# A change to a kernel

A Trainium2 kernel in raw Bass. Each change is traced through the code before it is run; then its result is given, and at the end why.

## The inputs

From the reference program:

~~~python
D_MODEL = 1024
BATCH = 1
SEQ = 256
DEPTH = 2
NORM_EPS = 1e-6
N_MOD = 6
Q_BLOCK = 128
NEG_INF = -1e30
SSD_HEADS = 16
SSD_HEAD_DIM = 64
SSD_INNER = SSD_HEADS * SSD_HEAD_DIM
SSD_STATE = 128
SSD_GROUPS = 2
SSD_CONV = 4
SSD_CONV_CH = SSD_INNER + 2 * SSD_GROUPS * SSD_STATE
SSD_CHUNK = 128
MLA_HEADS = 8
MLA_Q_RANK = 384
MLA_KV_RANK = 256
MLA_NOPE = 64
MLA_ROPE = 32
MLA_V = 64
ROPE_THETA = 10000.0
GLA_HEADS = 4
GLA_DK = 128
GLA_DV = 256
GLA_GATE_RANK = 16
GLA_GATE_NORM = 16.0
GLA_CHUNK = 64
NSA_HEADS = 8
NSA_GROUPS = 2
NSA_HEAD_DIM = 64
NSA_CMP_BLOCK = 32
NSA_CMP_STRIDE = 16
NSA_CMP_HIDDEN = 256
NSA_SEL_BLOCK = 64
NSA_N_SEL = 16
NSA_WINDOW = 512
NSA_FORCE = 1e4
FFN_HIDDEN = -(-8 * D_MODEL // (3 * 256)) * 256
L0_SIZES = (SSD_INNER, SSD_CONV_CH, SSD_HEADS, MLA_Q_RANK, MLA_KV_RANK, MLA_ROPE)
L0_IN = sum(L0_SIZES)
L0_CAT = SSD_INNER + MLA_HEADS * MLA_V
L1_IN = sum(L1_SIZES)
L1_CAT = GLA_HEADS * GLA_DV + NSA_HEADS * NSA_HEAD_DIM
DEPTH_2 = 1
def setup_inputs(seed=0):
    out = dict(first_inputs(seed))
    for name, value in second_inputs(seed + 1).items():
        if name != "x":
            out[name + "_2"] = value
    return out
def setup_inputs(seed=0):
    import zlib
    import numpy as np
    out = dict(_drawn_inputs(seed))
    spreads = {}
    factors = {'l0_conv_b': 5.803,
     'l0_d_skip': 2.888,
     'l0_q_a_norm_g': 8.0,
     'l0_kv_a_norm_g': 3.098,
     'l1_ada_b': 2.788,
     'l1_b_gk': 8.0,
     'l1_cmp_pos': 3.804,
     'norm_mix_g_2': 8.0,
     'gmlp_norm_g_2': 8.0,
     'norm_xa_g_2': 8.0,
     'norm_mem_g_2': 8.0,
     'norm_ffn_g_2': 47.104,
     'final_g_2': 32.277}
    for name, (base, spread) in spreads.items():
        noise = np.random.default_rng([zlib.crc32(name.encode()), seed]).standard_normal(out[name].shape)
        drawn = base * np.exp(spread * noise) if base else spread * noise
        out[name] = jnp.asarray(drawn.astype(out[name].dtype))
    for name, factor in factors.items():
        out[name] = (out[name] * factor).astype(out[name].dtype)
    return out
~~~

## The kernel

This version passes the check below. Parts that the changes do not touch are left out, as marked.

~~~python
from contextlib import ExitStack
import numpy as np
import concourse.bass as bass
from concourse import mybir
F32 = mybir.dt.float32
F32R = mybir.dt.float32r
I32 = mybir.dt.int32
U32 = mybir.dt.uint32
ALU = mybir.AluOpType
ACT = mybir.ActivationFunctionType
AX = mybir.AxisListType.X
T = 256
EPS = 1e-6
NEG = -1e30
LOG_SET = "natural_log_exp_and_others"
TWO_PI_INV = float(np.float32(1.0 / (2.0 * np.pi)))
MAGIC = 12582912.0
PI_A = 6.28125
PI_B = float(np.float32(2.0 * np.pi - 6.28125) - np.float32(2.0 * np.pi - 6.28125) % np.float32(2.0 ** -20))
PI_C = float(np.float32(2.0 * np.pi - 6.28125 - PI_B))
PI_SAFE = 3.1415925
NRAW = 3
SLOT = 2048
NBLK = 3
BLK = 1024
SLOT_HEAD = np.array([g * 4 + j for j in range(4) for g in range(2)])
PV = [("ada_b0", 48), ("ada_b1", 48), ("g_mix_pre0", 8), ("g_mix_post0", 8), ("g_ffn_pre0", 8), ("g_ffn_post0", 8),
      ("g_mix_pre1", 8), ("g_mix_post1", 8), ("g_ffn_pre1", 8), ("g_ffn_post1", 8), ("c", 8),
      ("conv_w", 48), ("conv_b", 12), ("dt_bias", 1), ("a_log", 1), ("d_skip", 8), ("ssm_g", 8),
      ("qa_g", 3), ("kva_g", 2), ("b_gk", 4), ("gla_g", 2), ("cmp_pos", 16), ("g_mix2", 8), ("g_xa2", 8),
      ("g_mem2", 8), ("g_ffn2", 8), ("g_final2", 8)]
KC = [("ident", 128), ("ones", 128), ("tri", 128), ("iota", 128), ("cneg", 128), ("eps", 1), ("one", 1),
      ("inv", 1), ("sgn", 1), ("j16", 16), ("ind", 8)]
NARENA = 26368
STAGES = ("pro", "proj0", "ssd", "mla", "ffn0", "mix1", "gla", "nsa", "ffn1", "mix2", "moba", "xa", "route", "gates",
          "experts")
LOADS = ("kc", "pv", "x", "rst128", "pos", *[f"ada{g}{h}" for g in range(4) for h in range(2)], "gk2", "lm", "rst64",
         "cmp_w2", "cbias", "cmask", "alibi", "cos2", "sin2", "gmlp_ws", "gmlp_bs0", "gmlp_bs1", "gmlp_g", "mem",
         "subkeys", *[f"back{q}" for q in range(1, 8)])
ALL, ROT, ACC = list(range(8)), [4, 5, 6, 7], [0, 1, 2, 3]
HALVES = list(range(16, 32)) + list(range(16))
LEVELS = (0, 32, 16, 8, 4, 2, 1)
FILLS = (2, 2, 2, 1, 1, 1, 2)
NPRE = 22
# ... lines 45 to 50 stand in the diff
def steps(i):
    n = STEP1 - STEP0
    return range((i - STEP0) * 64 // n, (i - STEP0 + 1) * 64 // n) if STEP0 <= i < STEP1 else range(0)
def offsets(spec):
    out, at = {}, 0
    for name, n in spec:
        out[name] = (at, n)
        at += n
    return out, at
class Counts:
    def __init__(self):
        self.of, self.first = {}, True
    def note(self, key, sem, n):
        if self.first:
            assert key not in self.of, key
            self.of[key] = (sem, n)
        assert self.of[key] == (sem, n), key
    def at(self, *key):
        return self.of.get(key, (None, 1)) if self.first else self.of[key]
class Done:
    def __init__(self, counts, sems):
        self.counts, self.sems = counts, sems
    def begin(self, stage):
        self.sem, self.n = self.sems[stage], 0
    def __call__(self, *keys):
        self.n += 1
        self.last = (self.sem, self.n)
        for key in keys:
            self.counts.note(key, *self.last)
        return self.sem, 1
    def mark(self, *key):
        self.counts.note(key, *self.last)
class Silent:
    def then_inc(self, sem, n):
        return self
    def wait_ge(self, sem, n):
        return self
    def issue(self, *args, **kw):
        return self
    matmul = transpose = activation = preload_act_table_set = tensor_tensor = tensor_scalar = issue
    scalar_tensor_tensor = tensor_copy = copy_predicated = tensor_reduce = reciprocal = tensor_tensor_scan = memset = issue
    stream_shuffle = max = max_index = match_replace = dma_start = issue
class Banks:
    def __init__(self, counts, tiles):
        self.counts, self.tiles, self.of = counts, tiles, {}
    def begin(self):
        self.turn, self.order, self.holds = 0, ALL, {}
    def take(self, e, *key):
        b = self.order[self.turn % len(self.order)]
        self.turn += 1
        self.hold(e, b, *key)
        return self.tiles[b]
    def hold(self, e, b, *key):
        if b in self.holds:
            e.wait_ge(*self.counts.at("out", *self.holds[b]))
        self.of[key], self.holds[b] = b, key
    def tile(self, *key):
        return self.tiles[self.of[key]] if key in self.of else self.tiles[0]
def weight_order():
    out = []
    def some(name, *which):
        out.extend((name, i) for i in which)
    def ffn(layer):
        for i in range(11):
            some(f"w_gate{layer}", i)
            some(f"w_up{layer}", i)
            if i:
                some(f"w_down{layer}", i - 1)
        some(f"w_down{layer}", 10)
    for name, n in (("w_low", 3), ("w_xbc", 6), ("w_z", 4), ("w_out0a", 1), ("w_qh", 2), ("w_kh", 2), ("w_kvv", 1)):
        some(name, *range(n))
    some("w_out0a", 1, 2, 3)
    some("w_out0b", 0, 1)
    ffn(0)
    for name, n in (("w_glr", 1), ("w_gqk", 4), ("w_gv", 4), ("w_gg", 4), ("w_ncd", 2), ("w_nq", 2), ("w_ngate", 1),
                    ("cmp_w1", 2), ("w_nks", 1)):
        some(name, *range(n))
    some("cmp_w1", 2, 3)
    for name, n in (("w_nvs", 1), ("w_out1a", 4), ("w_out1b", 2)):
        some(name, *range(n))
    ffn(1)
    for name, n in (("w_mqk", 4), ("w_gu", 2), ("w_gmv", 2), ("w_mv", 2), ("w_gab", 8), ("gmlp_proj", 2),
                    ("moba_proj", 2), ("w_out2", 4), ("xa_k", 2), ("xa_v", 1), ("xa_q", 2)):
        some(name, *range(n))
    some("xa_v", 1)
    some("xa_o", 0, 1)
    some("peer_q", *range(8))
    some("peer_down", *range(NST // 2))
    some("peer_up", *range(NST // 2))
    for i in range(NST // 2, 64):
        some("peer_down", i)
        some("peer_up", i)
    return out
WHOLE = ("w_qh", "w_kh", "w_kvv", "w_ngate", "cmp_w1")
class Weights:
    def __init__(self, counts, D, raw, whi, wlo, slots):
        self.counts, self.D, self.raw, self.whi, self.wlo, self.slots = counts, D, raw, whi, wlo, slots
        self.slabs = weight_order()
        self.slab_no = {key: n for n, key in enumerate(self.slabs)}
        self.blocks, self.block_no = [], {}
        def ahead(keys):
            for name, i in keys:
                for half in range(-(-D[name][i].shape[1] // BLK)):
                    self.block_no[name, i, half] = len(self.blocks)
                    self.blocks.append((name, i, half))
        order = [key for key in self.slabs if key[0] not in WHOLE]
        first = order.index(("peer_up", 0))
        ahead(order[:first])
        def half_slab(name, k):
            self.block_no[name, k // 2, k % 2] = len(self.blocks)
            self.blocks.append((name, k // 2, k % 2))
        for i in range(NST - 1):
            half_slab("peer_up", i)
        for i in range(NST, 128):
            half_slab("peer_down", i)
            half_slab("peer_up", i - 1)
        half_slab("peer_up", 127)
    def begin(self):
        self.at_pe, self.at_slab, self.at_hi, self.at_lo = -1, 0, 0, {"V": 0, "G": 0}
    def slab(self, n):
        name, i = self.slabs[n]
        k = n % NRAW
        return self.raw[:, k * SLOT:k * SLOT + self.D[name][i].shape[1]], (self.slots[k], 16 * (n // NRAW + 1))
    def last(self, name, i, width=128):
        at = i * width
        return self.block_no[name, at // SLOT, (at % SLOT) // BLK]
    def lo_engine(self, j):
# ... lines 178 to 184 stand in the diff
        w, ready = self.slab(self.slab_no[name, i])
        k = (j % NBLK) * BLK
        return w[:, half * BLK:half * BLK + cols], self.whi[:, k:k + cols], self.wlo[:, k:k + cols], ready
    def tile(self, e, name, i, width=128):
        at = i * width
        j = self.last(name, i, width)
        if j != self.at_pe:
            self.at_pe = j
            self.at_slab = max(self.at_slab, self.slab_no[self.blocks[j][:2]])
            e.wait_ge(*self.counts.at("lo", j))
        _, hi, lo, _ = self.parts(j)
        c = at % BLK
        return hi[:, c:c + width], lo[:, c:c + width], j if c + width == hi.shape[1] else None
    def whole(self, e, name, i):
        w, ready = self.slab(self.slab_no[name, i])
        self.at_slab = max(self.at_slab, self.slab_no[name, i])
        e.wait_ge(*ready)
        return w
    def due(self):
        return self.at_slab + 4
class Memory:
    def __init__(self, sb):
        self.arena, self.top = sb("arena", [128, NARENA]), 0
        self.raw = sb("raw", [128, NRAW * SLOT])
        self.whi, self.wlo = sb("whi", [128, NBLK * BLK], F32R), sb("wlo", [128, NBLK * BLK], F32R)
        hhi, hlo = sb("hhi", [128, 2048], F32R), sb("hlo", [128, 2048], F32R)
        chi, clo = sb("chi", [128, 2048], F32R), sb("clo", [128, 2048], F32R)
        self.pv_t, self.kc_t = sb("pv_t", [128, offsets(PV)[1]]), sb("kc_t", [128, offsets(KC)[1]])
        self.x_t, self.hT_t = sb("x_t", [128, 2048]), sb("hT_t", [128, 2048])
        self.mod_t, self.gs_t = sb("mod_t", [128, 96]), sb("gs_t", [128, 24])
        self.rs_t, self.small = sb("rs_t", [128, 1024]), sb("small", [128, 64])
        def tiles8(ap):
            return ap[:, :].rearrange("p (a t) -> p a t", a=8)
        self.hH, self.hL, self.cH, self.cL = tiles8(hhi), tiles8(hlo), tiles8(chi), tiles8(clo)
        self.hT = tiles8(self.hT_t)
        self.x, self.upd = (ap[:, :].rearrange("p (a c) -> p a c", a=2) for ap in (self.x_t, self.hT_t))
        self.rs4 = self.rs_t[:, :].rearrange("p (a t) -> p a t", a=4)
        self.silu_c, self.coef, self.gate_g = self.gs_t[:, 0:8], self.gs_t[:, 8:16], self.gs_t[:, 16:24]
        pvo, kco = offsets(PV)[0], offsets(KC)[0]
        def pv(name, i=0, n=None, rows=128):
            o, w = pvo[name]
            return self.pv_t[0:rows, o + i:o + i + (w if n is None else n)]
        def kc(name, i=0, n=None, rows=128):
            o, w = kco[name]
            return self.kc_t[0:rows, o + i:o + i + (w if n is None else n)]
        self.pv, self.kc = pv, kc
        self.ident, self.ones, self.tri, self.iota = kc("ident"), kc("ones"), kc("tri"), kc("iota")
        self.places()
    def alloc(self, n, *dims):
        ap = self.arena[:, self.top:self.top + n]
        self.top += n
        assert self.top <= NARENA, self.top
        if len(dims) == 2:
            return ap.rearrange("p (a b) -> p a b", a=dims[0])
        if len(dims) == 3:
            return ap.rearrange("p (a b c) -> p a b c", a=dims[0], b=dims[1])
        return ap
    def places(self):
        alloc = self.alloc
        self.tmp = alloc(2048, 8, T)
        self.junk = self.arena[:, 0:1024]
        self.diag = self.arena[:, 1024:1280].rearrange("p (a c) -> p a c", a=2)
        self.ada_acc, self.ada_ring = alloc(512), alloc(2048, 2, 1024)
        mark = self.top
        self.first_layer()
        self.top = mark
        self.act = alloc(1024, 4, T)
        self.top = mark
        self.second_layer()
        self.top = mark
        self.second_block()
        self.top = 0
        self.peer()
        self.top = 0
        self.top = 4096
        self.fin, self.rows_end = alloc(2048, 2, 1024), alloc(1024)
    def first_layer(self):
        alloc = self.alloc
        self.rst = alloc(T)[0:16, :]
        self.cosT, self.sinT = alloc(T), alloc(T)
# ... lines 265 to 278 left out
        self.xd, self.xdd, self.dec, self.st = alloc(2048, 2, 1024), alloc(1024), alloc(16), alloc(1024)
# ... lines 280 to 358 left out
def program(nc, D, out_dram):
    with ExitStack() as ctx:
# ... lines 361 to 370 left out
        V = Done(counts, {s: sem(f"vector_{s}") for s in STAGES})
        A = Done(counts, {s: sem(f"scalar_{s}") for s in STAGES})
        G = Done(counts, {s: sem(f"gpsimd_{s}") for s in STAGES})
# ... lines 374 to 381 left out
        net = Net(m, psum, pairs, counts, P, V, A, G, landed, ada_landed, spilled, kept, out_sent, W, banks, D, spill_dram,
# ... lines 383 to 402 left out
class Net:
    def __init__(self, m, psum, pairs, counts, P, V, A, G, landed, ada_landed, spilled, kept, out_sent, W, banks, D,
                 spill_dram, out):
        self.m, self.psum, self.pairs, self.at, self.P, self.V, self.A, self.G = m, psum, pairs, counts.at, P, V, A, G
# ... lines 407 to 497 left out
        for half in range(2):
# ... lines 499 to 574 left out
            for kt in range(nk // 128):
                e.wait_ge(*self.at("out", nm, "turn", h0, kt))
    def pe_heads(self, e, nm, qt, v_of, PT):
        self.pe_turned(e, nm, 8, 128 * (qt + 1))
        ps = self.banks.take(e, nm, "heads")
        for h in range(8):
            for kt in range(qt + 1):
                i = e.matmul(ps[64 * (h % 2):64 * (h % 2) + 64, (h // 2) * 128:(h // 2 + 1) * 128], v_of(h, kt),
                             PT[:, kt, h, :], start=kt == 0, stop=kt == qt, skip_group_check=True)
        i.then_inc(*self.P(("full", nm, "heads")))
    def pe_pro(self, e):
        m = self.m
        self.pe_norm(e, "mix0", m.x)
        for g in range(4):
            ps = self.banks.take(e, "mod", g)
            if g % 2:
                for k in range(8):
                    e.wait_ge(*self.at("scaled", g, k))
                    for j in range(4):
                        i = e.matmul(ps[:, j * 128:(j + 1) * 128], m.ada4[:, g, k // 2, (k % 2) * 512 + j * 128:
                                                                         (k % 2) * 512 + j * 128 + 128], m.ones,
                                     start=k == 0 and j == 0, stop=k == 7, skip_group_check=True)
            else:
                e.wait_ge(*self.at("summed", g))
                for j in range(4):
                    i = e.matmul(ps[:, j * 128:(j + 1) * 128], m.acc4[:, g, j * 128:(j + 1) * 128], m.ones, start=j == 0,
                                 stop=True, skip_group_check=True)
            i.then_inc(*self.P(("full", "mod", g)))
        self.P.mark("end", "pro", "P")
    def pe_proj0(self, e):
        m = self.m
        for i in range(3):
            self.pe_linear(e, "w_low", i, 8, 2, m.hH, m.hL, None if i else "mix0", eager=True)
        for i in range(6):
            self.pe_linear(e, "w_xbc", i, 8, 2, m.hH, m.hL)
            if i == 0:
                e.wait_ge(*self.at("low_squares"))
                self.pe_rstd(e, "qa", [range(0, 3)], m.tmp, lambda j: None)
                self.pe_rstd(e, "kva", [range(3, 5)], m.tmp, lambda j: None)
        e.wait_ge(*self.at("cs"))
        ps = self.banks.take(e, "dt_cs")
        for c in range(2):
            e.transpose(ps[:, 16 * c:16 * c + 16], m.dt[:, c * 128:(c + 1) * 128], m.kc("ident", 0, 16, 16))
            i = e.transpose(ps[:, 32 + 16 * c:48 + 16 * c], m.cs[:, c * 128:(c + 1) * 128], m.kc("ident", 0, 16, 16))
        i.then_inc(*self.P(("full", "dt_cs")))
    def pe_decays(self, e, h0):
        m = self.m
        ps = self.banks.take(e, "decay", h0)
        for i in range(2):
            t = e.matmul(ps[:, i * 256:(i + 1) * 256], bc(m.kc("ident", h0 + i, 1, 16), [16, 128]), m.cs, start=True,
                         stop=True, skip_group_check=True)
        t.then_inc(*self.P(("full", "decay", h0)))
    def pe_ssd(self, e):
        m = self.m
        for i in range(4):
            self.pe_linear(e, "w_z", i, 8, 2, m.hH, m.hL, eager=True)
            self.pe_decays(e, 4 * i)
            self.pe_decays(e, 4 * i + 2)
            if i < 2:
                e.wait_ge(*self.at("xc", 5))
                for j0 in range(0, 8, 4):
                    ps = self.banks.take(e, "xs", i, j0)
                    for j in range(4):
                        t = e.transpose(ps[:, j * 128:(j + 1) * 128], m.xc[:, j0 + j, i * 128:(i + 1) * 128], m.ident)
                    t.then_inc(*self.P(("full", "xs", i, j0)))
            elif i == 2:
                ps = self.banks.take(e, "b_tok")
                for g in range(2):
                    t = e.transpose(ps[:, g * 128:(g + 1) * 128], m.xc[:, 8 + g, 0:128], m.ident)
                t.then_inc(*self.P(("full", "b_tok")))
                ps = self.banks.take(e, "cb_scores")
                for c in range(2):
                    for g in range(2):
                        t = e.matmul(ps[:, (2 * c + g) * 128:(2 * c + g + 1) * 128], m.xc[:, 8 + g, c * 128:(c + 1) * 128],
                                     m.xc[:, 10 + g, c * 128:(c + 1) * 128], start=True, stop=True, skip_group_check=True)
                t.then_inc(*self.P(("full", "cb_scores")))
        e.wait_ge(*self.at("xdd"))
        e.wait_ge(*self.at("out", "b_tok"))
        for g in range(2):
            ps = self.banks.take(e, "state", g)
# ... lines 655 to 660 stand in the diff
            ps = self.banks.take(e, "y", i)
            for i2 in range(2):
                for hh in range(2):
                    h = 2 * (i + i2) + hh
                    o = ps[64 * hh:64 * hh + 64, i2 * 256:i2 * 256 + 256]
                    e.matmul(o[:, 0:128], m.xd[:, 0, 64 * h:64 * h + 64], m.E[:, 0, h, :], start=True, stop=True,
                             skip_group_check=True)
                    e.matmul(o[:, 128:256], m.xd[:, 1, 64 * h:64 * h + 64], m.E[:, 1, h, :], start=True, stop=False,
                             skip_group_check=True)
                    t = e.matmul(o[:, 128:256], m.st[:, 64 * h:64 * h + 64], m.cd[:, h, :], start=False, stop=True,
                                 skip_group_check=True)
            t.then_inc(*self.P(("full", "y", i)))
        self.P.mark("end", "ssd", "P")
    def pe_heads_in(self, e, name, i, kt, x, rows):
        w = self.W.whole(e, name, i).rearrange("p (k c) -> p k c", k=kt)
        for h0 in range(4 * i, 4 * i + 4, 2):
            ps = self.banks.take(e, name, h0)
            for h in (h0, h0 + 1):
                for k in range(kt):
                    t = e.matmul(ps[0:rows, (h - h0) * 256:(h - h0) * 256 + T], w[:, k, (h % 4) * rows:(h % 4 + 1) * rows],
                                 x[:, k, :], start=k == 0, stop=k == kt - 1, skip_group_check=True)
            keys = [("whole", name, i)] if h0 % 4 else []
            t.then_inc(*self.P(("full", name, h0), *keys))
    def pe_mla(self, e):
        m = self.m
        e.wait_ge(*self.at("low_normed"))
        for i in range(2):
            self.pe_heads_in(e, "w_qh", i, 3, m.qa, 96)
        self.pe_rstd(e, "ssm", [range(0, 4), range(4, 8)], m.tmp, lambda j: e.wait_ge(*self.at("y_square", j // 2 * 2)))
        for i in range(2):
            self.pe_heads_in(e, "w_kh", i, 2, m.kva, 64)
        w = self.W.whole(e, "w_kvv", 0).rearrange("p (k c) -> p k c", k=2)
        for tt in range(2):
            ps = self.banks.take(e, "w_kvv", tt)
            for k in range(2):
                t = e.matmul(ps[:, :], m.kva[:, k, tt * 128:(tt + 1) * 128], w[:, k, :], start=k == 0, stop=k == 1,
                             skip_group_check=True)
            keys = [("whole", "w_kvv", 0)] if tt else []
            t.then_inc(*self.P(("full", "w_kvv", tt), *keys))
        self.P.mark("mla_in", "P")
        self.banks.order = ROT
        e.wait_ge(*self.at("mla_rope"))
        e.wait_ge(*self.at("out", "w_kvv", 1))
        for qt in range(2):
            nk = 128 * (qt + 1)
            def score(out, h):
                return e.matmul(out, m.qn[0:96, h, qt * 128:(qt + 1) * 128], m.kn[0:96, h, 0:nk], start=True, stop=True,
                                skip_group_check=True)
            self.pe_scores(e, f"mla{qt}", 8, nk, score)
            self.pe_out(e, "w_out0a", range(4 * qt, 4 * qt + 4), m.cH, m.cL, qt == 0, False, "mix0_post", "ssm")
            self.pe_turn(e, f"mla{qt}", 8, nk, m.St0)
            self.pe_heads(e, f"mla{qt}", qt, lambda h, kt: m.vt0[:, kt, 64 * h:64 * h + 64], m.PT0)
        self.pe_gate_rows(e, "mix0_post", 0, 2, 0, 4)
        self.pe_heads_split(e, "mla")
        self.pe_out(e, "w_out0b", range(4), m.hH, m.hL, False, True, "mix0_post")
    def pe_heads_split(self, e, nm):
        for qt in range(2):
            e.wait_ge(*self.at("out", f"{nm}{qt}", "heads"))
    def pe_ffn0(self, e):
        self.pe_ffn(e, 0)
    def pe_ffn1(self, e):
        self.pe_ffn(e, 1)
    def pe_ffn(self, e, layer):
        m = self.m
        self.P.mark("end", f"mixer{layer}", "P")
        self.pe_norm(e, f"ffn{layer}", m.x)
        for i in range(11):
            self.pe_linear(e, f"w_gate{layer}", i, 8, 2, m.hH, m.hL, None if i else f"ffn{layer}")
            self.pe_linear(e, f"w_up{layer}", i, 8, 2, m.hH, m.hL)
            if i:
                self.pe_down(e, layer, i - 1)
        self.pe_gate_rows(e, f"ffn{layer}_post", layer, 5, *(() if layer else (1, 1)))
        self.pe_down(e, layer, 10)
    def pe_down(self, e, layer, i):
        m, nm = self.m, f"ffn{layer}_post"
        if i == 0:
            for b in ACC:
                self.banks.hold(e, b, nm, "acc", b)
        e.wait_ge(*self.at("hi", f"act{layer}", i))
        e.wait_ge(*self.at("lo", f"act{layer}", i))
# ... lines 741 to 745 left out
    def pe_mix1(self, e):
# ... lines 747 to 750 left out
        self.pe_linear(e, "w_glr", 0, 8, 1, m.hH, m.hL, "mix1")
        for i in range(4):
            self.pe_linear(e, "w_gqk", i, 8, 2, m.hH, m.hL)
            if i == 0:
                e.wait_ge(self.landed["gk2"], 16)
                e.wait_ge(*self.at("out", "w_glr", 0))
# ... lines 757 to 762 left out
    def pe_gla(self, e):
# ... lines 764 to 768 left out
        e.wait_ge(*self.at("out", "w_gqk", 3))
# ... lines 770 to 901 left out
    def pe_mix2(self, e):
# ... lines 903 to 906 left out
        for i in range(4):
            self.pe_linear(e, "w_mqk", i, 8, 2, m.hH, m.hL, None if i else "mix2")
# ... lines 909 to 925 left out
    def pe_moba(self, e):
# ... lines 927 to 947 left out
        for i in range(4):
            self.pe_linear(e, "gmlp_proj", i, 4, 2, m.cH[:, 4:8, :], m.cL[:, 4:8, :])
        self.P.mark("gates_read", "P")
        self.pe_heads_split(e, "moba")
        for i in range(4):
            self.pe_linear(e, "moba_proj", i, 4, 2, m.cH[:, 0:4, :], m.cL[:, 0:4, :])
        self.banks.order = ROT
        self.pe_out(e, "w_out2", range(4), m.hH, m.hL, True, False, "w_out2", "merged")
        self.pe_norm(e, "mem", m.mem)
        self.pe_out(e, "w_out2", range(4, 8), m.hH, m.hL, False, True, "w_out2", "merged")
    def pe_xa(self, e):
        m = self.m
        for i in range(2):
            self.pe_linear(e, "xa_k", i, 8, 2, m.cH, m.cL, None if i else "mem")
        self.pe_norm(e, "xa", m.x)
        self.pe_linear_tok(e, "xa_v", 0, 8, m.cH, m.cL)
        for i in range(2):
            self.pe_linear(e, "xa_q", i, 8, 2, m.hH, m.hL, None if i else "xa")
        e.wait_ge(*self.at("out", "xa_q", 1))
# ... lines 967 to 971 left out
        self.pe_linear_tok(e, "xa_v", 1, 8, m.cH, m.cL)
# ... lines 973 to 982 left out
        self.pe_out(e, "xa_o", range(4), m.hH, m.hL, True, True, "xa_o")
# ... lines 984 to 1007 left out
    def pe_expert_down(self, e, i):
        m = self.m
        ps = self.banks.take(e, "expert", i)
        for k in range(8):
            self.pe_mm3(e, ps[:, 0:T], self.W.tile(e, "peer_down", 8 * i + k), m.hH[:, k, :], m.hL[:, k, :], k == 0, k == 7,
# ... lines 1013 to 1067 left out
    def cut_lo(self, e, X, upto):
        who = "V" if X is self.V else "G"
# ... lines 1070 to 1079 left out
        m, V = self.m, self.V
# ... lines 1081 to 1129 left out
        m, V = self.m, self.V
# ... lines 1131 to 1149 left out
        m, V = self.m, self.V
# ... lines 1151 to 1155 left out
        m, V = self.m, self.V
# ... lines 1157 to 1160 left out
        m, V = self.m, self.V
# ... lines 1162 to 1167 left out
        m, V = self.m, self.V
# ... lines 1169 to 1189 left out
        m, V = self.m, self.V
# ... lines 1191 to 1202 left out
        m, V = self.m, self.V
# ... lines 1204 to 1241 left out
        m, V = self.m, self.V
# ... lines 1243 to 1294 left out
    def ve_proj0(self, e):
        m, V = self.m, self.V
        e.memset(m.xb[:, :, 0:3], 0.0).then_inc(*V(("xb_zero",)))
        for i in range(3):
            self.ve_linear(e, "w_low", i, 8, 2, eager=True)
            if i == 1:
                e.wait_ge(*self.at("out", "w_low", 1))
# ... lines 1302 to 1348 left out
        m, V = self.m, self.V
# ... lines 1350 to 1357 left out
    def ve_ssd(self, e):
        m, V = self.m, self.V
# ... lines 1360 to 1379 left out
        e.wait_ge(*self.at("xd", 0))
        e.tensor_tensor(out=m.xdd.rearrange("p (h d) -> p h d", d=64), in0=m.xd[:, 0, :].rearrange("p (h d) -> p h d", d=64),
# ... lines 1382 to 1401 left out
        m, V = self.m, self.V
# ... lines 1403 to 1437 left out
        m, V = self.m, self.V
# ... lines 1439 to 1461 left out
    def ve_mix1(self, e):
        m, V = self.m, self.V
# ... lines 1464 to 1467 left out
        self.ve_linear(e, "w_glr", 0, 8, 1)
        e.wait_ge(*self.at("full", "w_glr", 0))
        e.tensor_copy(m.glr, self.banks.tile("w_glr", 0)[0:16, 0:T]).then_inc(*V(("out", "w_glr", 0)))
        for i in range(4):
            self.ve_linear(e, "w_gqk", i, 8, 2)
# ... lines 1473 to 1490 left out
    def ve_gla(self, e):
        m, V = self.m, self.V
# ... lines 1493 to 1502 left out
        for lev in range(7):
# ... lines 1504 to 1520 left out
            if lev < 6:
                d4, x4, q4, k4 = (halves_of(ap, n) for ap in (m.Dl, xf, qf, kf))
                if lev == 0:
                    e.wait_ge(*self.at("out", "w_gqk", 3))
# ... lines 1525 to 1565 left out
        m, V = self.m, self.V
# ... lines 1567 to 1578 left out
        m, V = self.m, self.V
# ... lines 1580 to 1585 left out
        m, V = self.m, self.V
# ... lines 1587 to 1654 left out
    def ve_mix2(self, e):
        m, V = self.m, self.V
# ... lines 1657 to 1662 left out
        for i in range(4):
            self.ve_linear(e, "w_mqk", i, 8, 2)
            if i % 2:
                x = (m.mq, m.mk)[i // 2]
                e.wait_ge(*self.at("out", "w_mqk", i))
# ... lines 1668 to 1691 left out
        m, V = self.m, self.V
# ... lines 1693 to 1708 left out
    def ve_moba(self, e):
        m, V = self.m, self.V
# ... lines 1711 to 1723 left out
        for i in range(4):
            s = slice(2 * i, 2 * i + 2)
            self.ve_linear(e, "gmlp_proj", i, 4, 2)
            p = self.banks.tile("gmlp_proj", i)[:, :].rearrange("p (a t) -> p a t", a=2)
            e.wait_ge(*self.at("full", "gmlp_proj", i))
            e.wait_ge(*self.at("out", "w_gab", 4 + i))
            e.scalar_tensor_tensor(out=m.gb[:, s, :], in0=m.gb[:, s, :], scalar=1.0, in1=p, op0=ALU.add,
                                   op1=ALU.mult).then_inc(*V(("out", "gmlp_proj", i)))
        e.wait_ge(*V.last)
        for i in range(4):
            s = slice(2 * i, 2 * i + 2)
            self.ve_linear(e, "moba_proj", i, 4, 2)
            p = self.banks.tile("moba_proj", i)[:, :].rearrange("p (a t) -> p a t", a=2)
            e.wait_ge(*self.at("full", "moba_proj", i))
            e.scalar_tensor_tensor(out=m.ga[:, s, :], in0=m.ga[:, s, :], scalar=1.0, in1=p, op0=ALU.add,
                                   op1=ALU.mult).then_inc(*V(("out", "moba_proj", i)))
# ... lines 1740 to 1746 left out
        self.ve_out(e, "w_out2", range(4))
# ... lines 1748 to 1750 left out
        self.cut_lo(e, V, self.W.last("w_out2", 31) + 3)
        self.ve_normed(e, "mem", m.pv("g_mem2"), None, None, m.cH, m.cL)
        self.ve_out(e, "w_out2", range(4, 8))
    def ve_xa(self, e):
        m, V = self.m, self.V
        self.ve_sum(e, "w_out2", "xa")
        for i in range(2):
            self.ve_linear(e, "xa_k", i, 8, 2)
        self.cut_lo(e, V, self.W.last("xa_v", 0, 256) + 2)
        self.ve_normed(e, "xa", m.pv("g_xa2"), None, None, m.hH, m.hL)
        self.ve_linear_tok(e, "xa_v", 0, 8)
        for i in range(2):
            self.ve_linear(e, "xa_q", i, 8, 2)
        self.ve_scores(e, "xa", 8, 256, 128.0 ** -0.5, None, m.St2)
        self.ve_linear_tok(e, "xa_v", 1, 8)
# ... lines 1766 to 1768 left out
        self.ve_out(e, "xa_o", range(4), 1)
        self.ve_sum(e, "xa_o", "peer")
        V.mark("end", "xa", "V")
    def ve_top16(self, e, nm, rows, wait):
        V = self.V
# ... lines 1774 to 1789 left out
        m, V = self.m, self.V
# ... lines 1791 to 1822 left out
    def ve_block(self, e, i):
        self.cut_lo(e, self.V, self.W.last("peer_down", 8 * i))
    def ve_bits(self, e, w):
        m, V = self.m, self.V
# ... lines 1827 to 1830 left out
        m, V = self.m, self.V
# ... lines 1832 to 1842 left out
    def ve_unpack(self, e):
        m, V = self.m, self.V
# ... lines 1845 to 1855 left out
        self.ve_block(e, VLO0)
# ... lines 1857 to 1865 left out
        self.ve_block(e, VLO0 + 1)
        self.ve_bits(e, 0)
        self.ve_block(e, VLO0 + 2)
        e.wait_ge(*V.last)
        self.ve_pick(e, 0, 0)
        self.ve_block(e, VLO0 + 3)
        self.ve_bits(e, 1)
        self.ve_block(e, VLO0 + 4)
        e.wait_ge(*V.last)
        self.ve_pick(e, 1, 0)
        self.ve_block(e, VLO0 + 5)
        for b in range(1, 4):
# ... lines 1878 to 1880 left out
            if b < 3:
                self.ve_block(e, VLO0 + 5 + b)
# ... lines 1883 to 1889 left out
        self.ve_cuts(e, "peer_down", 8 * STEP0 - 1)
    def ve_gates(self, e):
        m, V = self.m, self.V
# ... lines 1893 to 1899 left out
        for i in range(STEP0, NST):
            for n in steps(i):
                self.ve_one_hots(e, n)
            self.ve_cuts(e, "peer_down", 8 * i + 7)
    def ve_one_hots(self, e, n):
        m, V = self.m, self.V
# ... lines 1906 to 1916 left out
        m, V = self.m, self.V
# ... lines 1918 to 1939 left out
    def ve_experts(self, e):
        m, V = self.m, self.V
        self.ve_weigh(e, 0)
        for i in range(128):
            if i + 1 >= NST and i < 127:
                self.ve_cuts(e, "peer_down", 8 * (i + 2) - 1)
# ... lines 1946 to 2024 left out
    def se_x_square(self, e, nm, src, tt, half, at=48):
# ... lines 2026 to 2040 left out
    def se_norm(self, e, nm, src, at=48):
# ... lines 2042 to 2062 left out
        for half in range(2):
# ... lines 2064 to 2108 left out
    def se_proj0(self, e):
        m, A = self.m, self.A
        self.se_linear(e, "w_low", 0, 8, 2, m.qa[:, 0:2, :])
        self.se_linear(e, "w_low", 1, 8, 2)
        p = self.banks.tile("w_low", 1)[:, :].rearrange("p (a t) -> p a t", a=2)
        e.wait_ge(*self.at("full", "w_low", 1))
        e.activation(m.qa[:, 2:3, :], p[:, 0:1, :], ACT.Copy, scale=1.0).then_inc(*A())
        e.activation(m.kp, p[:, 1, :], ACT.Copy, scale=1.0).then_inc(*A(("out", "w_low", 1)))
        self.se_linear(e, "w_low", 2, 8, 2, m.kva)
# ... lines 2118 to 2227 left out
    def se_mix1(self, e):
# ... lines 2229 to 2231 left out
        self.se_normed(e, "mix1", m.coef, m.mod(1, 0), m.hH, "w_glr")
        for eng in "PVG":
            e.wait_ge(*self.at("end", "ffn0", eng))
        self.se_linear(e, "w_glr", 0, 8, 1)
        for i in range(4):
            self.se_linear(e, "w_gqk", i, 8, 2, (m.gq, m.gk)[i // 2][:, 2 * (i % 2):2 * (i % 2) + 2, :],
# ... lines 2238 to 2322 left out
    def se_mix2(self, e):
        m, A = self.m, self.A
        A.mark("end", "ffn1", "A")
        self.se_normed(e, "mix2", m.pv("g_mix2"), None, m.hH, "w_mqk")
        for eng in "PVG":
            e.wait_ge(*self.at("end", "ffn1", eng))
        for i in range(4):
            self.se_linear(e, "w_mqk", i, 8, 2, (m.mq, m.mk)[i // 2][:, 2 * (i % 2):2 * (i % 2) + 2, :])
# ... lines 2331 to 2344 left out
    def se_moba(self, e):
# ... lines 2346 to 2359 left out
        for i in range(4):
            self.se_linear(e, "gmlp_proj", i, 4, 2)
        for i in range(4):
            s = slice(2 * i, 2 * i + 2)
            self.se_linear(e, "moba_proj", i, 4, 2)
# ... lines 2365 to 2369 left out
        self.se_out(e, "w_out2", range(4))
# ... lines 2371 to 2373 left out
        self.cut_hi(e, self.W.last("w_out2", 31) + 3)
        self.se_normed(e, "mem", m.pv("g_mem2"), None, m.cH)
        self.se_out(e, "w_out2", range(4, 8))
    def se_xa(self, e):
        m, A = self.m, self.A
        self.se_norm(e, "xa", "w_out2")
        for i in range(2):
            self.se_linear(e, "xa_k", i, 8, 2, m.mq[:, 2 * i:2 * i + 2, :])
        self.cut_hi(e, self.W.last("xa_v", 0, 256) + 2)
        self.se_normed(e, "xa", m.pv("g_xa2"), None, m.hH)
        self.se_linear_tok(e, "xa_v", 0, 8, m.vt2[:, :, 0:256])
        for i in range(2):
            self.se_linear(e, "xa_q", i, 8, 2, m.mk[:, 2 * i:2 * i + 2, :])
        self.se_scores(e, "xa", 8, 256, m.St2)
        self.se_linear_tok(e, "xa_v", 1, 8, m.vt2[:, :, 256:512])
# ... lines 2389 to 2391 left out
        self.se_out(e, "xa_o", range(4), 1)
        self.se_norm(e, "peer", "xa_o")
# ... lines 2394 to 2420 left out
    def se_expert_down(self, e, i):
        m = self.m
        self.se_cuts(e, "peer_down", 8 * i + 7)
# ... lines 2424 to 2452 left out
    def gpsimd(self, e):
        e.wait_ge(self.landed["kc"], 16)
        e.wait_ge(self.landed["pv"], 16)
        for stage, run in (("pro", self.ge_pro), ("proj0", self.ge_proj0), ("ssd", self.ge_ssd), ("mla", self.ge_mla),
# ... lines 2457 to 2459 left out
            self.G.begin(stage)
            run(e)
    def ge_cuts(self, e, name, last, width=128):
        self.cut_lo(e, self.G, self.W.last(name, last, width) + 2)
    def ge_normed(self, e, nm, out, H, L):
        for j in range(1, 8, 2):
            e.wait_ge(*self.at("hi", nm, j))
            e.wait_ge(*self.at("whole", nm, j))
            e.tensor_tensor(out=L[:, j, :], in0=out[:, j, :], in1=H[:, j, :].bitcast(F32), op=ALU.subtract).then_inc(
                *self.G(("lo", nm, j)))
    def ge_split(self, e, nm, x):
        m = self.m
        for j in range(8):
            e.wait_ge(*self.at("hi", nm, j))
            e.tensor_tensor(out=m.cL[:, j, :], in0=x[:, j, :], in1=m.cH[:, j, :].bitcast(F32), op=ALU.subtract).then_inc(
                *self.G(("lo", nm, j)))
    def ge_pro(self, e):
        m = self.m
        self.cut_lo(e, self.G, 2)
# ... lines 2479 to 2481 left out
    def ge_proj0(self, e):
        self.ge_cuts(e, "w_low", 47)
        self.ge_cuts(e, "w_xbc", 95)
    def ge_ssd(self, e):
        m = self.m
        for i in range(4):
            self.ge_cuts(e, "w_z", 16 * i + 15)
            if i < 2:
                e.wait_ge(*self.at("out", "xs", i, 4))
                e.wait_ge(*self.at("out", "dt_cs"))
                e.tensor_tensor(out=m.xd[:, i, :].rearrange("p (h d) -> p h d", d=64),
                                in0=m.xs_tok[:, i, :].rearrange("p (h d) -> p h d", d=64),
                                in1=bc(m.dt_tok[:, i, :].unsqueeze(2), [128, 16, 64]), op=ALU.mult).then_inc(
                                    *self.G(("xd", i)))
# ... lines 2496 to 2507 left out
    def ge_ffn(self, e, layer):
        m = self.m
        self.G.mark("end", f"mixer{layer}", "G")
        self.cut_lo(e, self.G, self.W.last(f"w_gate{layer}", 0) + 2)
# ... lines 2512 to 2518 left out
    def ge_mix1(self, e):
        m = self.m
        self.G.mark("end", "ffn0", "G")
        self.cut_lo(e, self.G, self.W.last("w_glr", 0) + 2)
        self.ge_normed(e, "mix1", m.hT, m.hH, m.hL)
        self.G.mark("end", "mix1_split", "G")
        self.ge_cuts(e, "w_glr", 7)
        self.ge_cuts(e, "w_gqk", 63)
# ... lines 2527 to 2537 left out
        for at in (0, 2, 4, 6):
            self.ge_cuts(e, "w_out1a", 8 * (at + 2) - 1)
        self.ge_cuts(e, "w_out1b", 31)
    def ge_mix2(self, e):
        m = self.m
        self.G.mark("end", "ffn1", "G")
        self.cut_lo(e, self.G, self.W.last("w_mqk", 0) + 2)
        self.ge_cuts(e, "w_mqk", 63)
        self.ge_cuts(e, "w_gu", 31)
        self.ge_cuts(e, "w_gmv", 15, 256)
    def ge_moba(self, e):
# ... lines 2549 to 2551 left out
        self.ge_cuts(e, "gmlp_proj", 31)
        self.ge_cuts(e, "moba_proj", 31)
        self.ge_cuts(e, "w_out2", 31)
        self.cut_lo(e, self.G, self.W.last("w_out2", 31) + 3)
        self.ge_cuts(e, "w_out2", 63)
    def ge_xa(self, e):
        m = self.m
        self.ge_cuts(e, "xa_k", 31)
        self.cut_lo(e, self.G, self.W.last("xa_v", 0, 256) + 2)
        self.ge_cuts(e, "xa_v", 7, 256)
        self.ge_cuts(e, "xa_q", 31)
        self.ge_cuts(e, "xa_v", 15, 256)
        self.ge_cuts(e, "xa_o", 31)
        self.G.mark("end", "xa", "G")
    def ge_route(self, e):
        m = self.m
        self.cut_lo(e, self.G, self.W.last("peer_q", 0) + 2)
        self.ge_cuts(e, "peer_q", 127)
        self.ge_cuts(e, "peer_down", 8 * NPRE - 1)
    def ge_gates(self, e):
        self.ge_cuts(e, "peer_down", 8 * NST - 1)
    def ge_experts(self, e):
        self.ge_cuts(e, "peer_up", 8 * 128 - 1)
    def sync(self, e):
# ... lines 2576 to 2589 left out
        for n, (name, i) in enumerate(self.W.slabs):
# ... lines 2591 to 2612 left out
            if n >= NRAW:
# ... lines 2614 to 2616 left out
                else:
                    for half in range(-(-D[old][i_old].shape[1] // BLK)):
                        e.wait_ge(*self.at("lo", self.W.block_no[old, i_old, half]))
# ... lines 2620 to 2630 left out
    def sp_gla(self, e):
# ... lines 2632 to 2635 left out
        e.wait_ge(*self.at("end", "mix1_split", "G"))
# ... lines 2637 to 2726 left out
    half = 32
# ... lines 2728 to 2734 left out
def layout(I):
    I = {k: np.asarray(v) for k, v in I.items()}
# ... lines 2737 to 2767 left out
    D["w_low"] = tiles(np.concatenate([qa, dt, zero(48), kpe, zero(32), kva], 1))
# ... lines 2769 to 2774 left out
    D["w_gqk"] = tiles(np.concatenate([gq, gk], 1))
    D["w_gv"], D["w_glr"], D["w_gg"] = tiles(gv, 256), tiles(np.concatenate([glr, zero(112)], 1)), tiles(gg)
# ... lines 2777 to 2790 left out
    D["w_mqk"] = tiles(np.concatenate([mq, mk], 1))
# ... lines 2792 to 2797 left out
    D["moba_proj"], D["gmlp_proj"] = tiles(I["moba_w_proj_2"][0]), tiles(I["gmlp_w_proj_2"][0])
    D["w_out2"] = by_rows(I["w_out_2"][0])
    D["xa_q"] = tiles(I["xa_w_q_2"][0])
    xk, xv = np.split(I["xa_w_kv_2"][0], 2, 1)
    D["xa_k"], D["xa_v"] = tiles(xk), tiles(xv, 256)
    D["xa_o"] = by_rows(I["xa_w_o_2"][0])
# ... lines 2804 to 2806 left out
    D["peer_down"] = c(wd.transpose(1, 4, 2, 3, 0)).reshape(64, 128, 2048)
# ... lines 2808 to 2825 left out
~~~

## The check

Each version is built for the chip and then run in the instruction-level simulator with its race detector on. The run must end, and the outputs must be finite and agree with the reference within bounds. A version can fail by a data race, a semaphore race, a deadlock, NaN or inf, wrong values, a read of memory that it has not written, or a refusal by the build. The simulator fills memory that was never written with NaN and refuses most reads of bytes that still belong to an earlier tile.

## Change 1, to the kernel above

~~~diff
--- before.py
+++ after.py
@@ -45,6 +45,8 @@
 NST = 72
 STEP0, STEP1 = 18, 68
 VLO0 = 10
+FIRST = (("w_low", 0, 0), ("w_low", 0, 1), ("w_low", 1, 0), ("w_glr", 0, 0), ("w_gqk", 0, 0), ("w_gqk", 0, 1),
+         ("w_mqk", 0, 0), ("w_mqk", 0, 1), ("w_mqk", 1, 0))
 FREE = {1: 5, 2: 21, 3: 15, 4: 31, 5: 47, 6: 63, 7: 79}
 BACK = {8: (1, 0), 10: (1, 1), 25: (2, 0), 27: (2, 1), 31: (3, 0), 34: (3, 1), 37: (4, 0), 40: (4, 1), 52: (5, 0),
         55: (5, 1), 68: (6, 0), 71: (6, 1), 84: (7, 0), 87: (7, 1)}
@@ -178,7 +180,11 @@
         name, i, half = self.blocks[j]
         if name[:6] in ("w_gate", "w_up0", "w_up1", "w_down"):
             return ("V", "G")[j % 2]
-        return "V" if name[:5] == "peer_" and j >= self.block_no["peer_down", VLO0 // 2, VLO0 % 2] else "G"
+        if name[:5] == "peer_":
+            return "V" if j >= self.block_no["peer_down", VLO0 // 2, VLO0 % 2] else "G"
+        if name in ("gmlp_proj", "moba_proj", "w_out2", "xa_k", "xa_v", "xa_q", "xa_o"):
+            return "G"
+        return "G" if (name, i, half) in FIRST else "V"
     def parts(self, j):
         name, i, half = self.blocks[j]
         cols = min(BLK, self.D[name][i].shape[1] - half * BLK)
@@ -655,6 +661,8 @@
             e.matmul(ps[:, :], m.b_tok[:, g, :], m.xdd[:, g * 512:(g + 1) * 512], start=True, stop=True,
                      skip_group_check=True).then_inc(*self.P(("full", "state", g)))
         for i in range(0, 8, 2):
+            if i == 0:
+                e.wait_ge(*self.at("xd", 1))
             if i % 4 == 0:
                 e.wait_ge(*self.at("mixed", i // 4))
                 e.wait_ge(*self.at("out", "state", i // 4))
~~~

### Trace

1. The diff, hunk by hunk.
   - Hunk 1 adds the constant `FIRST`, nine (slab, half) keys of `w_low`, `w_glr`, `w_gqk` and `w_mqk`.
   - Hunk 2 alters `lo_engine`: `peer_` is split at `VLO0` as before, seven names stay on "G", `FIRST` stays on "G", every other block outside `ffn` goes to "V". It touches slots of `wlo` (`(j % 3) * 1024`) and who increments for `("lo", j)`.
   - Hunk 3 adds a PE wait on `("xd", 1)` before the first `y` bank. No shape, bank or allocation changes.

2. Are the `FIRST` keys the ones GpSimd cuts ahead? `ge_pro` runs `self.cut_lo(e, self.G, 2)`: blocks 0, 1, 2. A `w_low` slab has 16 tiles of 128 = 2048 columns, two blocks, so these are (0,0), (0,1), (1,0). `ge_mix1` goes to `last("w_glr", 0) + 2`; `w_glr` is one block of 1024, so its successors are `w_gqk` (0,0) and (0,1). `ge_mix2` goes to `last("w_mqk", 0) + 2`: (0,0), (0,1), (1,0). All nine match.

3. Is any block left with no cutter, or two? `cut_lo` takes `who` from the engine, and `at_lo` has one cursor each for "V" and "G". `lo_engine` is a function of j, so each block has one owner. GpSimd passes over what is now Vector's. Vector already owns half of `ffn` and late `peer_` blocks, so the operation and operands are legal there.

4. Does Vector reach its new blocks? `ve_proj0` calls `ve_linear` for each `w_low`, `ve_mix1` for `w_glr` and each `w_gqk`, `ve_mix2` for each `w_mqk`. In `ve_mix1` the consumer follows as separate lines, `e.wait_ge(*self.at("full", "w_glr", 0))` and `e.tensor_copy`, so `ve_linear` itself is not the evacuation; its place fits the cut. The bodies of `ve_linear`, `ve_out` and `cut_lo` are left out. `ve_moba` and `ve_xa` also contain `cut_lo(e, V, ...)`, so Vector's calls cover stages in which it owned nothing.

5. Can Vector wait on a bank whose weights it has yet to cut? First: `ve_linear("w_low", 1)` precedes `wait_ge(at("out", "w_low", 1))`. Middle: each `w_mqk` cut precedes `at("out", "w_mqk", i)`. Last printed mixer: `gmlp_proj` and `moba_proj` stay on GpSimd. The printed order goes forward with PE. The Vector order for `w_z`, `w_out0a`, `w_gv` and `w_nq` is in left-out lines; no cycle shows.

6. Is a `wlo` slot safe at a hand-over, say G block 2 to V block 5? PE waits for `("lo", 2)` before reading; block 5 reuses slot 2. The high cut of block 5 must follow PE's use of block 2, and the low cut reads that high part. The waiting lines are left out, but the same hand-over occurs each block in `ffn`, where 1024-column blocks alternate V and G over three slots, so owner change is an exercised case.

7. What order did GpSimd's cuts lend by accident? In `ge_ssd` each `xd[i]` follows the cut of `w_z` i and precedes that of `w_z` i+1. PE's wait for a later `w_z` low part therefore covered `xd[1]`. That cover goes now. PE reads `m.xd[:, 1, ...]` in the `y` loop; the new `e.wait_ge(*self.at("xd", 1))` comes at i = 0 and covers i = 2, 4, 6 on the same queue. `xd[0]` reaches PE through `("xdd")`, since Vector waits for `("xd", 0)` before writing it.

8. Can the new wait deadlock? GpSimd writes `xd[1]` after `("out", "xs", 1, 4)` and `("out", "dt_cs")`. PE issues both sources before the state matmuls, so the wait looks backwards.

9. Do other GpSimd products lose cover? `ge_normed` and `ge_split` increment `("lo", nm, j)`, which is its own key. `end` marks take GpSimd's last remaining increment, still its latest work. Is GpSimd now early enough to overwrite arena data? `xd` still waits for `xs`, which PE transposes after `pe_pro`. SP's slab reuse waits `("lo", block)` by key and follows the new owner.

10. Do Vector's counts shift harmfully? `note` records each key in the first pass, and `e.wait_ge(*V.last)` only becomes later. The Trainium skill calls VectorE's queue strict FIFO, and one engine's counter stays single-sourced.

11. The riskiest new access is PE's `xd[1]` read, closed by hunk 3. The residual risk is an unseen Vector order or accidental order. The forecast is a pass.

Verdict before the run: it passes the check (chance of passing: 70 in 100).

### Result

The version passed the check. It also gave the right result on a Trainium2 chip.

## Why change 1 passed

A near version failed with a data race:

~~~text
RaceCondition: Single-core race (core 0)
READ(arena) without proper synchronization with prior op WRITE(arena) which is Pool instruction #14, but this READ is only synchronized with Pool instructions through #13.
Prior Instruction I-21997 :  PL TensorTensor wait:S[vector_proj0]>=107 out=[dt.float32@arena_set+23120:[[26368, 128], [1, 1024]]] in=[dt.float32@arena_set+13056:[[26368, 128], [1, 1024]], dt.float32@arena_set+19216:[[26368, 128], [1, 16], [0, 64]]] op=AluOpType.mult  update:S[gpsimd_ssd]++1
[cut]
~~~

From that version to this one:

~~~diff
--- before.py
+++ after.py
@@ -662,4 +662,6 @@
                      skip_group_check=True).then_inc(*self.P(("full", "state", g)))
         for i in range(0, 8, 2):
+            if i == 0:
+                e.wait_ge(*self.at("xd", 1))
             if i % 4 == 0:
                 e.wait_ge(*self.at("mixed", i // 4))
~~~

It could most easily have broken at PE's reads of `m.xd[:, 1, 64 * h:64 * h + 64]` in the `y` loop. In the kernel before the change, `ge_ssd` wrote `xd[1]` between its cuts of `w_z` 2 and `w_z` 3, because `ge_cuts` runs two blocks ahead and a `w_z` slab is two blocks. PE's `e.wait_ge(*self.counts.at("lo", j))` for the `w_z` 3 blocks therefore also waited past that write. Hunk 2 gives every `w_z` block to Vector, because the name is in none of the "G" cases, so that cover goes.

The added `e.wait_ge(*self.at("xd", 1))` at `i == 0` restores the order for all four `y` banks on the PE queue. `xd[0]` has its own path: Vector waits for `("xd", 0)` before it writes `xdd`, and PE waits for `("xdd")`.

The near version lacks only this wait. Its message blames a Pool `TensorTensor` multiply, a 1024-column arena write that updates `gpsimd_ssd`, number 14, with the read ordered only through 13. Number 14 is likely `xd[1]` and 13 likely `xd[0]`, now adjacent in Pool order. The reading instruction is cut from the message, and PE's `y` matmul is the likely one. The rule, as the message puts it: a read of what Pool wrote must be synchronized with Pool instructions through the write it reads, here #14, and not only through an earlier one.

The trace in hindsight. The forecast was right. Step 7 decided it: it found the accidental cover that the `w_z` cuts gave `xd[1]`, and the near version's run confirms that the added wait is needed. One detail of step 7 is false: `ge_cuts` adds 2 to the last block, so `xd[i]` follows the cuts of `w_z` i+1 as well and precedes those of `w_z` i+2. The cover of `xd[1]` came from `w_z` 3, and the step's conclusion stands. Step 2's nine keys recount as three, one, two and three, and its block counts hold. Step 6's blocks 2 and 5 do share slot 2 and do change owner from GpSimd to Vector.

Steps 4, 5 and 6 rested partly on left-out lines, among them `cut_lo`, `ve_linear`, and Vector's order for `w_z`, `w_out0a`, `w_gv` and `w_nq`. The pass settles for the simulator that these give no deadlock, unowned block or slot race. On the chip, the stated result is a right output.

To carry over. When a change moves work off an in-order engine, check each remaining product of that engine for a reader whose only wait was on the moved work's later increment. Here a wait on the `w_z` cuts had also ordered the read of `xd[1]`.
